# A change to a kernel

A Trainium2 kernel in Tile. Each change is traced through the code before it is run; then its result is given, and at the end why.

## The inputs

From the reference program:

~~~python
D_MODEL = 1024
BATCH = 1
SEQ = 2048
DEPTH = 1
HEAD_DIM = 64
ATTN_WIDTH = D_MODEL // 2
CONV_WIDTH = D_MODEL // 4
POOL_WIDTH = D_MODEL // 4
MIX_WIDTH = ATTN_WIDTH + CONV_WIDTH + POOL_WIDTH
N_Q_HEADS = ATTN_WIDTH // HEAD_DIM
N_KV_HEADS = 2
KV_WIDTH = N_KV_HEADS * HEAD_DIM
CONV_K = 3
POOL_WINDOWS = (2, 4, 8, 16)
POOL_GROUP = POOL_WIDTH // len(POOL_WINDOWS)
IN_WIDTH = ATTN_WIDTH + 2 * KV_WIDTH + 3 * CONV_WIDTH + POOL_WIDTH
D_FF = 4 * D_MODEL
WINDOW = 128
BLOCK = 128
N_BUCKETS = 32
MAX_DISTANCE = 128
EPS = 1e-6
NEG = -1e30
kernel_name = "hymba_style_conv_swa_pool_hybrid"
_drawn_inputs = setup_inputs
def setup_inputs(seed: int = 0) -> dict:
    key = jax.random.key(seed)
    ks = jax.random.split(key, 14)
    f32 = jnp.float32
    nrm = lambda k, shape, s: jax.random.normal(k, shape, f32) * s
    return {
        "x": nrm(ks[0], (BATCH, SEQ, D_MODEL), 1.0),
        "norm1": 1.0 + nrm(ks[1], (DEPTH, D_MODEL), 0.02),
        "w_in": nrm(ks[2], (DEPTH, D_MODEL, IN_WIDTH), D_MODEL ** -0.5),
        "conv_w": nrm(ks[3], (DEPTH, CONV_K, CONV_WIDTH), CONV_K ** -0.5),
        "sinks": nrm(ks[4], (DEPTH, N_Q_HEADS), 0.5),
        "pool_w": nrm(ks[5], (DEPTH, len(POOL_WINDOWS), POOL_GROUP, POOL_GROUP), POOL_GROUP ** -0.5),
        "pool_scale": 1.0 + nrm(ks[6], (DEPTH, POOL_WIDTH), 0.02),
        "w_out": nrm(ks[7], (DEPTH, MIX_WIDTH, D_MODEL), MIX_WIDTH ** -0.5),
        "norm2": 1.0 + nrm(ks[8], (DEPTH, D_MODEL), 0.02),
        "w1": nrm(ks[9], (DEPTH, D_MODEL, D_FF), D_MODEL ** -0.5),
        "w2": nrm(ks[10], (DEPTH, D_FF, D_MODEL), D_FF ** -0.5),
        "rel_bias": nrm(ks[11], (N_BUCKETS, N_Q_HEADS), 0.2),
        "final_norm": 1.0 + nrm(ks[12], (D_MODEL,), 0.02),
    }
def setup_inputs(seed=0):
    import zlib
    import numpy as np
    out = dict(_drawn_inputs(seed))
    spreads = {}
    factors = {'norm1': 3.039,
     'sinks': 64.0,
     'pool_scale': 30.387,
     'norm2': 13.27,
     'rel_bias': 3.468,
     'final_norm': 8.313}
    for name, (base, spread) in spreads.items():
        noise = np.random.default_rng([zlib.crc32(name.encode()), seed]).standard_normal(out[name].shape)
        drawn = base * np.exp(spread * noise) if base else spread * noise
        out[name] = __import__('jax').numpy.asarray(drawn.astype(out[name].dtype))
    for name, factor in factors.items():
        out[name] = (out[name] * factor).astype(out[name].dtype)
    return out
~~~

## The kernel

This version passes the check below.

~~~python
import math
from contextlib import ExitStack
import numpy as np
import concourse.bass as bass
import concourse.tile as tile
from concourse import mybir
from concourse._compat import with_exitstack
from concourse.masks import make_identity
F32 = mybir.dt.float32
F32R = mybir.dt.float32r
I32 = mybir.dt.int32
AF = mybir.ActivationFunctionType
ALU = mybir.AluOpType
AX = mybir.AxisListType
PSUM = bass.MemoryType.PSUM
DRAM = bass.MemoryType.DRAM
P = 128
D = 1024
KC = D // P
S = 2048
T = 512
NB = S // T
HD = 64
NH = 8
NKV = 2
DFF = 4096
NBUCKET = 32
MAXDIST = 128
WINDOW = 128
EPS = 1e-6
NEG = -1e30
POOL_WINDOWS = (2, 4, 8, 16)
ELEN = 384
PG1, PG2, PGF = 0, 8, 16
PCW = 24
PPS = 30
PIW = 32
PIC = 34
PSK = PIC + 32
NPAR = PSK + NH
IN_ORDER = (4, 5, 0, 1, 12, 13, 2, 3, 8, 10, 6, 9, 11, 7)
HALF = S // 2
NBK = HALF // T
FCH = 8
FPC = DFF // FCH // P
def f32(ap):
    return ap.bitcast(F32)
@with_exitstack
def tile_trunk(
    ctx: ExitStack,
    tc: tile.TileContext,
    xT: bass.AP,
    win: bass.AP,
    wout: bass.AP,
    w1: bass.AP,
    w2: bass.AP,
    par: bass.AP,
    rel: bass.AP,
    oneh: bass.AP,
    pw: bass.AP,
    outT: bass.AP,
):
    nc = tc.nc
    pe, act, dve, gp, sp = nc.tensor, nc.scalar, nc.vector, nc.gpsimd, nc.sync
    cst = ctx.enter_context(tc.tile_pool(name="cst", bufs=1, side="left"))
    wp = ctx.enter_context(tc.tile_pool(name="wp", bufs=2, side="left"))
    dr = ctx.enter_context(tc.tile_pool(name="dr", bufs=1, space=DRAM))
    def opened(name, **kw):
        st = ExitStack()
        return st.enter_context(tc.tile_pool(name=name, reuse_waits="tile", **kw)), st
    seq = []
    for b in range(NB):
        seq += [win[c] for c in IN_ORDER]
        seq += [wout[c] for c in range(KC)]
    for h in range(2):
        for c in range(FCH):
            seq.append(w1[c * FPC])
            if c:
                seq += [w2[c - 1, i] for i in range(4)]
            seq += [w1[c * FPC + f] for f in range(1, FPC)]
        seq += [w2[FCH - 1, i] for i in range(4)]
    raws, parts = [], []
    SPLIT_LEAD = 2
    pH = None
    def w_load():
        i = len(raws)
        if i < len(seq):
            t = wp.tile([P, D], F32, tag="raw", name=f"wr{i}", bufs=2)
            sp.dma_start(t, seq[i])
            raws.append(t)
    def w_split(eng=gp):
        i = len(parts)
        r = raws[i].rearrange("p (k c) -> p k c", k=KC)
        if i < len(seq) - 1:
            hi = wp.tile([P, KC, P], F32R, tag="whi", name=f"wh{i}", bufs=3)
            lo = wp.tile([P, KC, P], F32R, tag="wlo", name=f"wl{i}", bufs=3)
            act.copy(hi, r)
            eng.tensor_tensor(out=lo, in0=r, in1=f32(hi), op=ALU.subtract)
            parts.append(([hi[:, m] for m in range(KC)], [lo[:, m] for m in range(KC)]))
            return
        his, los = [], []
        for d in range(2):
            hi = pH.tile([P, FPC, P], F32R, tag=f"hh0_{d}", name=f"wh{i}_{d}")
            lo = pH.tile([P, FPC, P], F32R, tag=f"hl0_{d}", name=f"wl{i}_{d}")
            rd = r[:, d * FPC : (d + 1) * FPC]
            act.copy(hi, rd)
            eng.tensor_tensor(out=lo, in0=rd, in1=f32(hi), op=ALU.subtract)
            his += [hi[:, m] for m in range(FPC)]
            los += [lo[:, m] for m in range(FPC)]
        parts.append((his, los))
    used = [0]
    late = []
    def w_next(ahead=SPLIT_LEAD):
        i = used[0]
        used[0] += 1
        while len(parts) <= min(i + ahead, len(seq) - 1):
            while len(raws) <= min(len(parts) + 1, len(seq) - 1):
                w_load()
            w_split()
        flush()
        return parts[i]
    def flush():
        while late:
            late.pop(0)()
    def mm3(ps, hi, lo, xh, xl, first, last):
        pe.matmul(ps, hi, xh, start=first, stop=False)
        pe.matmul(ps, hi, xl, start=False, stop=False)
        pe.matmul(ps, lo, xh, start=False, stop=last)
    prm = cst.tile([P, NPAR], F32, name="prm")
    ident = cst.tile([P, P], F32, name="ident")
    ones = cst.tile([P, 1], F32, name="ones")
    rstd2 = cst.tile([P, S // P], F32, name="rstd2")
    x1s = [[dr.tile([P, T], F32, name=f"x1s_{b}_{k}") for k in range(KC)] for b in range(NB)]
    esc = dr.tile([NH, P, ELEN], F32, name="esc")
    pA, sA = opened("pA", bufs=1, side="right")
    pB, sB = opened("pB", bufs=1, side="left")
    ps_mm, s1 = opened("ps_mm", bufs=3, space=PSUM)
    ps_sc, s2 = opened("ps_sc", bufs=1, space=PSUM)
    ps_tr, s3 = opened("ps_tr", bufs=2, space=PSUM)
    ps_av, s4 = opened("ps_av", bufs=1, space=PSUM)
    def tmp(name):
        return pB.tile([P, T], F32, tag="tmp", name=name, bufs=4)
    def rstd_of(accs, r, psp, tag, name):
        n = accs[0].shape[-1] // P
        ps = psp.tile([P, T], F32, tag=tag, name=f"pst_{name}")
        for j in range(n):
            for m, acc in enumerate(accs):
                pe.matmul(
                    ps[:, j : j + 1], acc[:, j * P : (j + 1) * P], ones, start=(m == 0), stop=(m == len(accs) - 1)
                )
        v = cst.tile([P, 4], F32, tag="nv", name=f"nv_{name}", bufs=2)[:, :n]
        y = cst.tile([P, 4], F32, tag="ny", name=f"ny_{name}", bufs=2)[:, :n]
        t = cst.tile([P, 4], F32, tag="nt", name=f"nt_{name}", bufs=2)[:, :n]
        dve.tensor_scalar(out=v, in0=ps[:, :n], scalar1=EPS, scalar2=None, op0=ALU.add)
        dve.tensor_scalar(
            out=y.bitcast(I32), in0=v.bitcast(I32), scalar1=-0.5, scalar2=1597463007.0,
            op0=ALU.mult, op1=ALU.add,
        )
        dve.tensor_scalar(out=v, in0=v, scalar1=-0.5, scalar2=None, op0=ALU.mult)
        for it in range(3):
            dve.tensor_tensor(out=t, in0=y, in1=y, op=ALU.mult)
            dve.tensor_tensor(out=t, in0=t, in1=v, op=ALU.mult)
            dve.scalar_tensor_tensor(
                out=(r if it == 2 else y), in0=t, scalar=1.5, in1=y, op0=ALU.add, op1=ALU.mult
            )
    def bcast(r, out, psp, tag, name):
        n = r.shape[-1]
        ps = psp.tile([P, T], F32, tag=tag, name=f"pbc_{name}")
        for j in range(n):
            pe.matmul(ps[:, j * P : (j + 1) * P], r[:, j : j + 1].to_broadcast([P, P]), ident, start=True, stop=True)
        if out is None:
            return ps[:, : n * P]
        act.copy(out, ps[:, : n * P])
        return out
    xr, xhl, rbs, nacc = {}, {}, {}, {}
    def norm_load(b, k):
        t = pA.tile([P, T], F32, tag="xr", name=f"xr{b}_{k}", bufs=KC)
        sp.dma_start(t, xT[k * P : (k + 1) * P, b * T : (b + 1) * T])
        xr[b, k] = t
    def norm_square(b, k, eng):
        if k == 0:
            nacc[b] = pB.tile([P, T], F32, tag="acc", name=f"acc{b}")
            act.activation(nacc[b], xr[b, k], AF.Square)
            return
        sq = tmp(f"sq{b}_{k}")
        act.activation(sq, xr[b, k], AF.Square)
        eng.tensor_tensor(out=nacc[b], in0=nacc[b], in1=sq, op=ALU.add)
    nr = {}
    def norm_rstd(b):
        nr[b] = cst.tile([P, 4], F32, tag="nr", name=f"r1_{b}", bufs=2)
        rstd_of([nacc[b]], nr[b], ps_tr, "tr", f"n1_{b}")
    def norm_bcast(b):
        rbs[b] = pB.tile([P, T], F32, tag="rb", name=f"rb{b}")
        bcast(nr[b], rbs[b], ps_tr, "tr", f"n1_{b}")
    def norm_apply(b, k):
        if k == 0:
            xhl[b] = (
                pA.tile([P, KC, T], F32R, tag="xh", name=f"xh{b}"), pA.tile([P, KC, T], F32R, tag="xl", name=f"xl{b}")
            )
        xh, xl = xhl[b]
        g = prm[:, PG1 + k : PG1 + k + 1]
        if b == 0:
            act.activation(xh[:, k], xr[b, k], AF.Copy, scale=g)
            dve.scalar_tensor_tensor(
                out=xl[:, k], in0=xr[b, k], scalar=g, in1=f32(xh[:, k]), op0=ALU.mult, op1=ALU.subtract
            )
            return
        hf = tmp(f"hf{b}_{k}")
        dve.scalar_tensor_tensor(out=hf, in0=xr[b, k], scalar=g, in1=rbs[b], op0=ALU.mult, op1=ALU.mult)
        act.copy(xh[:, k], hf)
        dve.tensor_tensor(out=xl[:, k], in0=hf, in1=f32(xh[:, k]), op=ALU.subtract)
    dve.memset(ones, 1.0 / D)
    warm = cst.tile([P, 1], F32, name="warm")
    act.dma_start(prm, par)
    act.activation(warm, ones, AF.Exp)
    for k in range(KC):
        norm_load(0, k)
        if k in (0, 2, 4):
            w_load()
    make_identity(nc, ident)
    for k in range(KC + 2):
        if k < KC:
            norm_apply(0, k)
        if k in (0, 2, 4):
            w_split(dve)
        if k >= 2:
            norm_square(0, k - 2, gp)
    bias = pA.tile([P, NH, 2 * P], F32, name="bias")
    def build_bias():
        oh = pA.tile([P, ELEN], F32, tag="pth", name="oh", bufs=3)
        rl = pA.tile([P, NH], F32, name="rl")
        gp.memset(oh, 0.0)
        gp.memset(rl, 1.0)
        sp.dma_start(oh[0 : NBUCKET + 1], oneh)
        sp.dma_start(rl[0:NBUCKET], rel)
        ps = ps_tr.tile([P, T], F32, tag="tr", name="pse")
        pe.matmul(ps[:NH, :ELEN], rl, oh, start=True, stop=True)
        e = tmp("e8")
        act.copy(e[:NH, :ELEN], ps[:NH, :ELEN])
        sp.dma_start(esc[:], e[:NH, :ELEN].unsqueeze(1).to_broadcast([NH, P, ELEN]))
        full = esc[:]
        skew = bass.AP(full.tensor, full.offset + P - 1, [[ELEN - 1, P], [P * ELEN, NH], [1, 2 * P]])
        sp.dma_start(bias, skew)
    pwh = cst.tile([P, 2, P], F32R, name="pwh")
    pwl = cst.tile([P, 2, P], F32R, name="pwl")
    pwr = pA.tile([P, 2, P], F32, tag="ptl", name="pwr", bufs=3)
    gp.memset(pwr, 0.0)
    def load_pw():
        for g in range(4):
            o = (g % 2) * 64
            sp.dma_start(pwr[o : o + 64, g // 2, o : o + 64], pw[g])
    def build_pw():
        act.copy(pwh, pwr)
        dve.tensor_tensor(out=pwl, in0=pwr, in1=f32(pwh), op=ALU.subtract)
    Kd = pA.tile([P, 4, P + T], F32R, name="Kd")
    VV = pA.tile([P, 5, NKV, P], F32R, name="VV")
    uu = pB.tile([P, 2, 2 + T], F32, name="uu")
    pp = pB.tile([P, 2, 16 + T], F32, name="pp")
    mxh = pB.tile([P, KC, T], F32R, name="mxh")
    mxl = pB.tile([P, KC, T], F32R, name="mxl")
    gp.memset(uu[:, :, 0:2], 0.0)
    gp.memset(pp[:, :, 0:16], 0.0)
    first = {}
    def start_first(tiles):
        ws = [w_next(0) for _ in tiles]
        xh, xl = xhl[0]
        pss = [ps_mm.tile([P, T], F32, tag="mm", name=f"pj0_{i}") for i in tiles]
        for step in range(KC + 2 * len(tiles) - 2):
            for n, ((hi, lo), ps) in enumerate(zip(ws, pss)):
                k = step - 2 * n
                if 0 <= k < KC:
                    mm3(ps, hi[k], lo[k], xh[:, k], xl[:, k], k == 0, k == KC - 1)
        first.update(zip(tiles, pss))
    def proj(b, i, mid=None, bank=None):
        if b == 0 and i in first:
            ps = first[i]
        else:
            hi, lo = w_next()
            xh, xl = xhl[b]
            ps = ps_mm.tile([P, T], F32, tag="mm", name=f"pj{b}_{i}") if bank is None else bank
            for k in range(KC):
                if k == KC // 2 and mid:
                    mid()
                mm3(ps, hi[k], lo[k], xh[:, k], xl[:, k], k == 0, k == KC - 1)
        return ps
    def scaled(b, i, ps):
        if b:
            return ps
        z = pB.tile([P, T], F32, tag="xo", name=f"z{i}", bufs=2)
        dve.tensor_tensor(out=z, in0=ps, in1=rbs[0], op=ALU.mult)
        return z
    def do_k(b, ps):
        if b:
            gp.tensor_copy(Kd[:, :, 0:P], f32(Kd[:, :, T : T + P]))
        for g in range(NKV):
            o = g * 64
            act.copy(Kd[o : o + 64, 2 * g, P:], ps[o : o + 64])
            dve.tensor_tensor(
                out=Kd[o : o + 64, 2 * g + 1, P:], in0=ps[o : o + 64], in1=f32(Kd[o : o + 64, 2 * g, P:]),
                op=ALU.subtract,
            )
            z = 64 - o
            late.append(
                lambda o=o, z=z, g=g: sp.dma_start(
                    f32(Kd[z : z + 64, 2 * g : 2 * g + 2, P:]), f32(Kd[o : o + 64, 2 * g : 2 * g + 2, P:])
                )
            )
    def do_v(b, ps):
        vt = ps
        if b:
            vt = tmp(f"vt{b}")
            act.copy(vt, ps)
            gp.tensor_copy(VV[:, 0], f32(VV[:, 4]))
        pt = ps_tr.tile([P, T], F32, tag="tr", name=f"pvt{b}")
        for j in range(4):
            pe.transpose(pt[:, j * P : (j + 1) * P], vt[:, j * P : (j + 1) * P], ident)
        pt = pt.rearrange("p (j g d) -> p j g d", j=4, g=NKV)
        for g in range(NKV):
            hi, lo = VV[:, 1:5, g, g * HD : (g + 1) * HD], VV[:, 1:5, g, (1 - g) * HD : (2 - g) * HD]
            act.copy(hi, pt[:, :, g])
            dve.tensor_tensor(out=lo, in0=pt[:, :, g], in1=f32(hi), op=ALU.subtract)
    Q = {}
    def do_q(b, i, ps):
        q = pA.tile([P, 2, T], F32R, tag=f"q{i}", name=f"q{b}_{i}")
        ql = tmp(f"ql{b}_{i}")
        for a in range(2):
            o = a * 64
            act.copy(q[o : o + 64, a], ps[o : o + 64])
            dve.tensor_tensor(
                out=ql[o : o + 64].bitcast(F32R), in0=ps[o : o + 64], in1=f32(q[o : o + 64, a]), op=ALU.subtract
            )
            z = 64 - o
            late.append(lambda o=o, z=z, a=a: sp.dma_start(f32(q[z : z + 64, a]), ql[o : o + 64]))
        Q[b, i] = q
    def att_scores(b, j, g):
        k0 = P if (b == 0 and j == 0) else 0
        n = 2 * P - k0
        sc = ps_sc.tile([P, 4, 2 * P], F32, tag="sc", name=f"sc{b}_{j}_{g}")
        for m in range(4):
            q = Q[b, 2 * g + m // 2]
            w = q[:, m % 2, j * P : (j + 1) * P]
            c = j * P + k0
            pe.matmul(sc[:, m, k0:], w, Kd[:, 2 * g, c : c + n], start=True, stop=False)
            pe.matmul(sc[:, m, k0:], w, Kd[:, 2 * g + 1, c : c + n], start=False, stop=True)
        s = pA.tile([P, 4, 2 * P + 1], F32, tag="s", name=f"s{b}_{j}_{g}", bufs=2)
        gp.tensor_copy(s[:, :, 2 * P], prm[:, PSK + 4 * g : PSK + 4 * g + 4])
        dve.scalar_tensor_tensor(
            out=s[:, :, k0 : 2 * P], in0=sc[:, :, k0:], scalar=1.0 / math.sqrt(HD),
            in1=bias[:, 4 * g : 4 * g + 4, k0:], op0=ALU.mult, op1=ALU.add,
        )
        nm = cst.tile([P, 4], F32, tag="nm", name=f"nm{b}_{j}_{g}", bufs=2)
        den = cst.tile([P, 4], F32, tag="den", name=f"den{b}_{j}_{g}", bufs=2)
        rd = cst.tile([P, 4], F32, tag="rd", name=f"rd{b}_{j}_{g}", bufs=2)
        dve.tensor_reduce(out=nm, in_=s[:, :, k0:], op=ALU.max, axis=AX.X, negate=True)
        for m in range(4):
            act.activation(
                s[:, m, k0:], s[:, m, k0:], AF.Exp, bias=nm[:, m : m + 1], accum_out=den[:, m : m + 1]
            )
        dve.reciprocal(out=rd, in_=den)
        dve.tensor_tensor(
            out=s[:, :, k0 : 2 * P], in0=s[:, :, k0 : 2 * P], in1=rd.unsqueeze(2).to_broadcast([P, 4, n]), op=ALU.mult
        )
        return b, j, g, s
    def att_trans(b, j, g, s):
        pts = []
        for kh in range(1 if (b == 0 and j == 0) else 0, 2):
            ps = ps_tr.tile([P, T], F32, tag="tr", name=f"pt{b}_{j}_{g}_{kh}")
            for m in range(4):
                pe.transpose(ps[:, m * P : (m + 1) * P], s[:, m, kh * P : (kh + 1) * P], ident)
            ph = pA.tile([P, T], F32R, tag="pth", name=f"pth{b}_{j}_{g}_{kh}", bufs=3)
            pl = pA.tile([P, T], F32R, tag="ptl", name=f"ptl{b}_{j}_{g}_{kh}", bufs=3)
            act.copy(ph, ps)
            dve.tensor_tensor(out=pl, in0=ps, in1=f32(ph), op=ALU.subtract)
            pts.append((kh, ph, pl))
        return b, j, g, pts
    def att_av(b, j, g, pts):
        av = ps_av.tile([P, T], F32, tag="av", name=f"av{b}_{j}_{g}")
        for n, (kh, ph, pl) in enumerate(pts):
            pe.matmul(av, VV[:, j + kh, g], ph, start=(n == 0), stop=False)
            pe.matmul(av, VV[:, j + kh, g], pl, start=False, stop=(n == len(pts) - 1))
        return b, j, g, av
    def att_out(b, j, g, av, eng):
        rows, other = slice(g * HD, (g + 1) * HD), slice((1 - g) * HD, (2 - g) * HD)
        o = tmp(f"ao{b}_{j}_{g}")[rows]
        act.copy(o, av[other])
        dve.tensor_tensor(out=o, in0=av[rows], in1=o, op=ALU.add)
        o = o.rearrange("p (m q) -> p m q", m=4)
        hi = mxh[rows, 0:4, j * P : (j + 1) * P]
        lo = mxl[rows, 0:4, j * P : (j + 1) * P]
        act.copy(hi, o)
        eng.tensor_tensor(out=lo, in0=o, in1=f32(hi), op=ALU.subtract)
    ct = {}
    def do_C(b, i, ps):
        ct[i] = tmp(f"ct{b}_{i}")
        act.copy(ct[i], ps)
    def do_hc(b, i, ps):
        if b:
            gp.tensor_copy(uu[:, i, 0:2], uu[:, i, T : T + 2])
        dve.tensor_tensor(out=uu[:, i, 2:], in0=ps, in1=ct[i], op=ALU.mult)
        y = pB.tile([P, T], F32, tag="cy", name=f"cy{b}_{i}", bufs=1)
        w = [prm[:, PCW + 3 * i + n : PCW + 3 * i + n + 1] for n in range(3)]
        act.activation(y, uu[:, i, 2 : 2 + T], AF.Copy, scale=w[2])
        for n in (1, 0):
            dve.scalar_tensor_tensor(
                out=y, in0=uu[:, i, n : n + T], scalar=w[n], in1=y, op0=ALU.mult, op1=ALU.add
            )
        ct["y", i] = y
    def do_B(b, i, ps):
        o = tmp(f"bo{b}_{i}")
        dve.tensor_tensor(out=o, in0=ps, in1=ct["y", i], op=ALU.mult)
        act.copy(mxh[:, 4 + i], o)
        dve.tensor_tensor(out=mxl[:, 4 + i], in0=o, in1=f32(mxh[:, 4 + i]), op=ALU.subtract)
    def do_p(b, i, ps):
        if b:
            gp.tensor_copy(pp[:, i, 0:16], pp[:, i, T : T + 16])
        act.copy(pp[:, i, 16:], ps)
        x = pp[:, i]
        def add(o, src, rows, lo, sh, dst0=0):
            gp.tensor_tensor(
                out=o[rows, lo:], in0=src[rows, lo:], in1=src[rows, lo - sh : 16 + T - sh], op=ALU.add
            )
        a = pB.tile([P, 16 + T], F32, tag="ps0", name=f"ps0{b}_{i}", bufs=1)
        c = pB.tile([P, 16 + T], F32, tag="ps1", name=f"ps1{b}_{i}", bufs=1)
        up, dn, al = slice(0, 64), slice(64, 128), slice(0, 128)
        if i == 0:
            add(c, x, up, 16, 1)
            add(a, x, dn, 14, 1)
            add(c, a, dn, 16, 2)
        else:
            add(a, x, al, 2, 1)
            add(c, a, al, 4, 2)
            add(a, c, al, 8, 4)
            add(c, a, dn, 16, 8)
        ct["s", i] = ((up, c), (dn, c)) if i == 0 else ((up, a), (dn, c))
    def do_pool(b, i):
        o = tmp(f"po{b}_{i}")
        x = pp[:, i]
        for rows, c in ct["s", i]:
            dve.scalar_tensor_tensor(
                out=o[rows], in0=c[rows, 16:], scalar=prm[rows, PIW + i : PIW + i + 1], in1=x[rows, 16:],
                op0=ALU.mult, op1=ALU.subtract,
            )
            if b == 0:
                ic = prm[rows, PIC + 16 * i : PIC + 16 * i + 16]
                dve.tensor_tensor(out=o[rows, 0:16], in0=c[rows, 16:32], in1=ic, op=ALU.mult)
                dve.tensor_tensor(out=o[rows, 0:16], in0=o[rows, 0:16], in1=x[rows, 16:32], op=ALU.subtract)
        oh = tmp(f"poh{b}_{i}").bitcast(F32R)
        ol = tmp(f"pol{b}_{i}").bitcast(F32R)
        act.copy(oh, o)
        dve.tensor_tensor(out=ol, in0=o, in1=f32(oh), op=ALU.subtract)
        ct["p", i] = (oh, ol)
    def do_pmix(b, i):
        oh, ol = ct["p", i]
        ps = ps_tr.tile([P, T], F32, tag="tr", name=f"ppm{b}_{i}")
        mm3(ps, pwh[:, i], pwl[:, i], oh, ol, True, True)
        sc = prm[:, PPS + i : PPS + i + 1]
        act.activation(mxh[:, 6 + i], ps, AF.Copy, scale=sc)
        dve.scalar_tensor_tensor(
            out=mxl[:, 6 + i], in0=ps, scalar=sc, in1=f32(mxh[:, 6 + i]), op0=ALU.mult, op1=ALU.subtract
        )
    acc2 = {}
    def out_proj(b, c):
        hi, lo = w_next()
        xo = pB.tile([P, T], F32, tag="xo", name=f"xo{b}_{c}", bufs=2)
        sp.dma_start(xo, xT[c * P : (c + 1) * P, b * T : (b + 1) * T])
        ps = ps_mm.tile([P, T], F32, tag="mm", name=f"po{b}_{c}")
        for n, k in enumerate((6, 7, 4, 5, 0, 1, 2, 3)):
            mm3(ps, hi[k], lo[k], mxh[:, k], mxl[:, k], n == 0, n == KC - 1)
        dve.tensor_tensor(out=xo, in0=ps, in1=xo, op=ALU.add)
        late.append(lambda: sp.dma_start(x1s[b][c], xo))
        if c == 0:
            acc2[b] = cst.tile([P, T], F32, tag="acc2", name=f"acc2_{b}")
            act.activation(acc2[b], xo, AF.Square)
        else:
            sq = tmp(f"sr{b}_{c}")
            act.activation(sq, xo, AF.Square)
            gp.tensor_tensor(out=acc2[b], in0=acc2[b], in1=sq, op=ALU.add)
    rb2 = {}
    def norm2_bcast(h, n, psp, tag):
        b = h * NBK + n
        rb2[b] = pH.tile([P, T], F32, tag="rb", name=f"rb2_{b}", bufs=2)
        bcast(rstd2[:, 4 * b : 4 * b + 4], rb2[b], psp, tag, f"n2_{b}")
    hh, hl = {}, {}
    def norm2_apply(h, k, n):
        b = h * NBK + n
        xx = pH.tile([P, T], F32, tag="xx", name=f"xx{b}_{k}", bufs=3)
        sp.dma_start(xx, x1s[b][k])
        hf = pH.tile([P, T], F32, tag="hf", name=f"hg{b}_{k}", bufs=2)
        dve.scalar_tensor_tensor(
            out=hf, in0=xx, scalar=prm[:, PG2 + k : PG2 + k + 1], in1=rb2[b], op0=ALU.mult, op1=ALU.mult
        )
        a = pH.tile([P, T], F32R, tag=f"hh{k}_{n}", name=f"hh{b}_{k}")
        l = pH.tile([P, T], F32R, tag=f"hl{k}_{n}", name=f"hl{b}_{k}")
        act.copy(a, hf)
        dve.tensor_tensor(out=l, in0=hf, in1=f32(a), op=ALU.subtract)
        hh[h, k, n], hl[h, k, n] = a, l
    units = [(j, g) for g in range(NKV) for j in range(4)]
    evac = {4: do_k, 5: do_v}
    for i in range(4):
        evac[i] = lambda b, ps, i=i: do_q(b, i, ps)
    for i in range(2):
        evac[6 + i] = lambda b, ps, i=i: do_B(b, i, ps)
        evac[8 + i] = lambda b, ps, i=i: do_C(b, i, ps)
        evac[10 + i] = lambda b, ps, i=i: do_hc(b, i, ps)
        evac[12 + i] = lambda b, ps, i=i: do_p(b, i, ps)
    NPRE = 4
    for b in range(NB):
        if b == 0:
            start_first(IN_ORDER[:3])
            load_pw()
            norm_rstd(0)
            build_bias()
            bank = ps_sc.tile([P, 2, T], F32, tag="sc", name="pj0_q")
            first[IN_ORDER[3]] = proj(0, IN_ORDER[3], bank=bank[:, 0])
            norm_bcast(0)
            build_pw()
        for i in IN_ORDER[:NPRE]:
            ps = proj(b, i)
            evac[i](b, scaled(b, i, ps))
        if b:
            rstd_of([acc2[b - 1]], rstd2[:, 4 * b - 4 : 4 * b], ps_tr, "tr", f"n2_{b - 1}")
        st1, st2 = {}, {}
        for n, i in enumerate(IN_ORDER[NPRE:]):
            if n < KC and b + 1 < NB:
                norm_load(b + 1, n)
            def mid(n=n):
                if n >= 2:
                    st2[n] = att_trans(*st1.pop(n - 2))
            ps = proj(b, i, mid)
            if n >= 2:
                av = att_av(*st2.pop(n))
            if n == 9:
                att_out(*av, dve)
            evac[i](b, scaled(b, i, ps))
            if 2 <= n < 9:
                att_out(*av, gp)
            if n < 8:
                st1[n] = att_scores(b, *units[n])
            if n == 2:
                do_pool(b, 0)
            elif n == 4:
                do_pool(b, 1)
                do_pmix(b, 0)
            elif n == 6:
                do_pmix(b, 1)
            if n >= 2 and b + 1 < NB:
                norm_square(b + 1, n - 2, gp)
        if b + 1 == NB:
            sA.close()
            pH, sH = opened("pH", bufs=1, side="right")
        for c in range(KC):
            if b + 1 < NB:
                if c == 2:
                    norm_rstd(b + 1)
                elif c == 3:
                    norm_bcast(b + 1)
                if c > 3:
                    for k in range(2 * c - 8, 2 * c - 6):
                        norm_apply(b + 1, k)
            else:
                if c == 0:
                    norm2_bcast(0, 0, ps_tr, "tr")
                    norm2_bcast(0, 1, ps_tr, "tr")
                norm2_apply(0, c, 0)
                norm2_apply(0, c, 1)
            out_proj(b, c)
    flush()
    for st in (sB, s4, s3, s2, s1):
        st.close()
    pY, sY = opened("pY", bufs=1, side="left")
    ps1, t1 = opened("ps1", bufs=2, space=PSUM)
    ps2, t2 = opened("ps2", bufs=2, space=PSUM)
    def tm2(name):
        return pY.tile([P, T], F32, tag="tm", name=name, bufs=5)
    hid = {}
    both = range(NBK)
    def mlp1(h, c, f):
        hi, lo = w_next()
        ps = [ps1.tile([P, T], F32, tag=f"a{n}", name=f"m{h}_{c}_{f}_{n}") for n in range(NBK)]
        for k in range(KC):
            for n in range(NBK):
                mm3(ps[n], hi[k], lo[k], hh[h, k, n], hl[h, k, n], k == 0, k == KC - 1)
        th = pY.tile([P, HALF], F32R, tag="th", name=f"th{h}_{c}_{f}", bufs=5)
        tl = pY.tile([P, HALF], F32R, tag="tl", name=f"tl{h}_{c}_{f}", bufs=5)
        for n in range(NBK):
            o = slice(n * T, (n + 1) * T)
            r = tm2(f"r{h}_{c}_{f}_{n}")
            act.activation(r, ps[n], AF.Relu)
            dve.tensor_tensor(out=r, in0=r, in1=r, op=ALU.mult)
            act.copy(th[:, o], r)
            dve.tensor_tensor(out=tl[:, o], in0=r, in1=f32(th[:, o]), op=ALU.subtract)
        hid[c, f] = (th, tl)
    def mlp2(h, c, y, after=lambda k: None):
        for i in range(4):
            hi, lo = w_next()
            for d in range(2):
                k = 2 * i + d
                ps = [ps2.tile([P, T], F32, tag=f"b{n}", name=f"o{h}_{c}_{k}_{n}") for n in both]
                for f in range(FPC):
                    th, tl = hid[c, f]
                    m = d * FPC + f
                    for n in both:
                        o = slice(n * T, (n + 1) * T)
                        mm3(ps[n], hi[m], lo[m], th[:, o], tl[:, o], f == 0, f == FPC - 1)
                for n in both:
                    dve.tensor_tensor(out=y[k, n], in0=ps[n], in1=y[k, n], op=ALU.add)
                after(k)
    def mlp2_last(c, ws, t0, w, y, after):
        n, off, o = t0 // T, t0 % T, slice(t0, t0 + w)
        for k in range(KC):
            hi, lo = ws[k // 2]
            ps = ps2.tile([P, T], F32, tag=f"b{n}", name=f"ol{t0}_{k}")[:, :w]
            for f in range(FPC):
                th, tl = hid[c, f]
                m = k % 2 * FPC + f
                mm3(ps, hi[m], lo[m], th[:, o], tl[:, o], f == 0, f == FPC - 1)
            yk = y[k, n][:, off : off + w]
            dve.tensor_tensor(out=yk, in0=ps, in1=yk, op=ALU.add)
            after(k)
    acc3, r3, rb3 = {}, {}, {}
    def final_square(t0, w, k, y):
        n, o = t0 % HALF // T, t0 % T
        yk = y[k, n][:, o : o + w]
        if k == 0:
            a = pY.tile([P, T], F32, tag="acc", name=f"acc3_{t0}", bufs=2)[:, :w]
            act.activation(a, yk, AF.Square)
            acc3[t0] = [a]
            return
        sq = tm2(f"sf{t0}_{k}")[:, :w]
        act.activation(sq, yk, AF.Square)
        if k < KC - 1:
            a = acc3[t0][0]
            gp.tensor_tensor(out=a, in0=a, in1=sq, op=ALU.add)
        else:
            acc3[t0].append(sq)
    def final_rstd(t0, w):
        r3[t0] = cst.tile([P, 4], F32, tag="nr3", name=f"r3_{t0}", bufs=2)[:, : w // P]
        rstd_of(acc3[t0], r3[t0], ps2, f"b{t0 // T % 2}", f"n3_{t0}")
    def final_bcast(t0, w, copy=True):
        out = pY.tile([P, T], F32, tag="rb", name=f"rb3_{t0}", bufs=2)[:, :w] if copy else None
        rb3[t0] = bcast(r3[t0], out, ps2, f"b{t0 // T % 2}", f"n3_{t0}")
    def final_apply(t0, w, k, y, m=1):
        n, off = t0 % HALF // T, t0 % T
        o = tm2(f"of{t0}_{k}")[:, : m * w].rearrange("p (m w) -> p m w", m=m)
        for j in range(m):
            dve.scalar_tensor_tensor(
                out=o[:, j], in0=y[k + j, n][:, off : off + w], scalar=prm[:, PGF + k + j : PGF + k + j + 1],
                in1=rb3[t0], op0=ALU.mult, op1=ALU.mult,
            )
        dst = outT[k * P : (k + m) * P, t0 : t0 + w].rearrange("(m p) w -> p m w", p=P)
        sp.dma_start(dst, o)
    def y_load(h, k, n):
        t = pY.tile([P, T], F32, tag=f"y{k}_{n}", name=f"y{h}_{k}_{n}")
        sp.dma_start(t, x1s[h * NBK + n][k])
        return t
    y0 = {(k, n): y_load(0, k, n) for k in range(KC) for n in both}
    y1 = {}
    for c in range(FCH):
        mlp1(0, c, 0)
        if c:
            mlp2(0, c - 1, y0)
        for f in range(1, FPC):
            mlp1(0, c, f)
            if c == 0 and f == 1:
                b = NB - 1
                rstd_of([acc2[b]], rstd2[:, 4 * b : 4 * b + 4], ps2, "b0", f"n2_{b}")
    for n in both:
        norm2_bcast(1, n, ps2, f"b{n}")
    def between(k):
        for n in both:
            final_square(n * T, T, k, y0)
            norm2_apply(1, k, n)
    mlp2(0, FCH - 1, y0, between)
    todo = [(k, n) for n in both for k in range(KC)]
    for c in range(FCH):
        mlp1(1, c, 0)
        if c == 0:
            for n in both:
                final_rstd(n * T, T)
        else:
            mlp2(1, c - 1, y1)
        for f in range(1, FPC):
            if c == 0:
                if f == 1:
                    for n in both:
                        final_bcast(n * T, T)
                for k, n in todo[(f - 1) * 6 : f * 6]:
                    final_apply(n * T, T, k, y0)
                    y1[k, n] = y_load(1, k, n)
            mlp1(1, c, f)
    ws = [w_next(0) for _ in range(4)]
    groups = [(0, T), (T, T // 2), (T + T // 2, T // 2)]
    for m, (t0, w) in enumerate(groups):
        def after(k, m=m, t0=t0, w=w):
            final_square(HALF + t0, w, k, y1)
            if m:
                p0, pw_ = groups[m - 1]
                p0 += HALF
                if k == 1:
                    final_rstd(p0, pw_)
                elif k == 3:
                    final_bcast(p0, pw_)
                elif k > 3:
                    for kk in range(2 * k - 8, 2 * k - 6, T // pw_):
                        final_apply(p0, pw_, kk, y1, T // pw_)
        mlp2_last(FCH - 1, ws, t0, w, y1, after)
    p0, pw_ = HALF + groups[-1][0], groups[-1][1]
    final_rstd(p0, pw_)
    final_bcast(p0, pw_, copy=False)
    for k in range(0, KC, 2):
        final_apply(p0, pw_, k, y1, 2)
    for st in (t2, t1, sY, sH):
        st.close()
def _one_hot():
    oh = np.zeros((NBUCKET + 1, ELEN), np.float32)
    half = NBUCKET // 2
    for n in range(ELEN):
        dist = 2 * P - 1 - n
        if 0 <= dist < WINDOW:
            d = dist
            if dist >= half:
                d = half + int(math.log(dist / half) / math.log(MAXDIST / half) * (NBUCKET - half))
            oh[min(d, NBUCKET - 1), n] = 1.0
        else:
            oh[NBUCKET, n] = NEG
    return oh
def _params(norm1, norm2, final_norm, conv_w, pool_scale, sinks):
    par = np.zeros((P, NPAR), np.float32)
    for col, g in ((PG1, norm1[0]), (PG2, norm2[0]), (PGF, final_norm)):
        par[:, col : col + KC] = g.reshape(KC, P).T
    par[:, PCW : PCW + 6] = conv_w[0].reshape(3, 2, P).transpose(2, 1, 0).reshape(P, 6)
    par[:, PPS : PPS + 2] = pool_scale[0].reshape(2, P).T
    par[:, PSK : PSK + NH] = sinks[0]
    for i in range(2):
        for a in range(2):
            w = POOL_WINDOWS[2 * i + a]
            rows = slice(64 * a, 64 * a + 64)
            par[rows, PIW + i] = 1.0 / w
            par[rows, PIC + 16 * i : PIC + 16 * i + 16] = 1.0 / np.minimum(np.arange(16) + 1, w)
    return par
def _col_tiles(w):
    r, c = w.shape
    return w.reshape(r // P, P, c // P, P).transpose(2, 1, 0, 3).reshape(c // P, P, r)
_OUT = ("out_0_dram", (D, S), "float32")
def kernel(**inputs):
    import concourse.bacc as _bacc
    from concourse.bass_utils import run_bass_kernel_spmd as _run
    a = {k: np.asarray(v) for k, v in inputs.items()}
    w2 = a["w2"][0].reshape(FCH, FPC, P, 4, 2, P).transpose(0, 3, 2, 4, 1, 5)
    wo = a["w_out"][0]
    wo = np.concatenate([wo[: NH * HD].reshape(NKV, NH // NKV, HD, D).transpose(1, 0, 2, 3).reshape(-1, D), wo[NH * HD :]])
    host = {
        "xT": a["x"][0].T,
        "win": _col_tiles(a["w_in"][0]),
        "wout": _col_tiles(wo),
        "w1": _col_tiles(a["w1"][0]),
        "w2": w2.reshape(FCH, 4, P, D),
        "par": _params(a["norm1"], a["norm2"], a["final_norm"], a["conv_w"], a["pool_scale"], a["sinks"]),
        "rel": a["rel_bias"],
        "oneh": _one_hot(),
        "pw": a["pool_w"][0],
    }
    nc = _bacc.Bacc("TRN2", target_bir_lowering=False, num_devices=1)
    arrays, args = {}, []
    for name, v in host.items():
        v = np.ascontiguousarray(v)
        arrays[f"in_{name}_dram"] = v
        args.append(nc.dram_tensor(f"in_{name}_dram", v.shape, mybir.dt.from_np(v.dtype), kind="ExternalInput").ap())
    args.append(nc.dram_tensor(_OUT[0], _OUT[1], F32, kind="ExternalOutput").ap())
    with tile.TileContext(nc, schedule_with_timeline_sim=True) as tc:
        tile_trunk(tc, *args)
    r = _run(nc, [arrays], core_ids=[0])
    return np.ascontiguousarray(r.results[0][_OUT[0]].T)[None]
~~~

## The check

Each version is built for the chip and then run in the instruction-level simulator with its race detector on. The run must end, and the outputs must be finite and agree with the reference within bounds. A version can fail by a data race, a semaphore race, a deadlock, NaN or inf, wrong values, a read of memory that it has not written, or a refusal by the build. The simulator fills memory that was never written with NaN and refuses most reads of bytes that still belong to an earlier tile. Tile gives a tile its slot at its first write; tiles of one tag take their slots in the order in which the code first writes them, while other ready work may be reordered; a deadlock over slots is found when the kernel is built. The race detector takes semaphore waits and drains, with what follows from them, as order. Queue order serves between TensorE's matmuls and transposes, except in the row-tile case below; on another engine it does not order a compute instruction's write after an earlier compute instruction's read, whatever the distance. It also counts as data races, when nothing orders them, two engines on one PSUM bank and 32-partition quadrant, reads included; two matmuls from different row tiles of one tiling mode into one bank and quadrant; and two Pool instructions in which different Q7 cores both read or both write the same 16 partitions, the cores being counted from each operand's start partition. A wait on an engine's compute instruction covers its earlier compute instructions. Most reads of SBUF or PSUM bytes last written under another tensor's name are refused, padding included.

## Change 1, to the kernel above

~~~diff
--- before.py
+++ after.py
@@ -38,7 +38,7 @@
 PIC = 34
 PSK = PIC + 32
 NPAR = PSK + NH
-IN_ORDER = (4, 5, 0, 1, 12, 13, 2, 3, 8, 10, 6, 9, 11, 7)
+IN_ORDER = (4, 0, 1, 5, 2, 3, 12, 13, 8, 10, 6, 9, 11, 7)
 HALF = S // 2
 NBK = HALF // T
 FCH = 8
@@ -274,6 +274,7 @@
     def proj(b, i, mid=None, bank=None):
         if b == 0 and i in first:
             ps = first[i]
+            flush()
         else:
             hi, lo = w_next()
             xh, xl = xhl[b]
@@ -409,7 +410,7 @@
         o = tmp(f"bo{b}_{i}")
         dve.tensor_tensor(out=o, in0=ps, in1=ct["y", i], op=ALU.mult)
         act.copy(mxh[:, 4 + i], o)
-        dve.tensor_tensor(out=mxl[:, 4 + i], in0=o, in1=f32(mxh[:, 4 + i]), op=ALU.subtract)
+        gp.tensor_tensor(out=mxl[:, 4 + i], in0=o, in1=f32(mxh[:, 4 + i]), op=ALU.subtract)
     def do_p(b, i, ps):
         if b:
             gp.tensor_copy(pp[:, i, 0:16], pp[:, i, T : T + 16])
@@ -447,7 +448,7 @@
         oh = tmp(f"poh{b}_{i}").bitcast(F32R)
         ol = tmp(f"pol{b}_{i}").bitcast(F32R)
         act.copy(oh, o)
-        dve.tensor_tensor(out=ol, in0=o, in1=f32(oh), op=ALU.subtract)
+        gp.tensor_tensor(out=ol, in0=o, in1=f32(oh), op=ALU.subtract)
         ct["p", i] = (oh, ol)
     def do_pmix(b, i):
         oh, ol = ct["p", i]
@@ -503,7 +504,7 @@
         evac[8 + i] = lambda b, ps, i=i: do_C(b, i, ps)
         evac[10 + i] = lambda b, ps, i=i: do_hc(b, i, ps)
         evac[12 + i] = lambda b, ps, i=i: do_p(b, i, ps)
-    NPRE = 4
+    NPRE = 3
     for b in range(NB):
         if b == 0:
             start_first(IN_ORDER[:3])
@@ -524,26 +525,24 @@
             if n < KC and b + 1 < NB:
                 norm_load(b + 1, n)
             def mid(n=n):
-                if n >= 2:
+                if 2 <= n < 10:
                     st2[n] = att_trans(*st1.pop(n - 2))
             ps = proj(b, i, mid)
-            if n >= 2:
+            if 2 <= n < 10:
                 av = att_av(*st2.pop(n))
-            if n == 9:
-                att_out(*av, dve)
             evac[i](b, scaled(b, i, ps))
-            if 2 <= n < 9:
+            if 2 <= n < 10:
                 att_out(*av, gp)
             if n < 8:
                 st1[n] = att_scores(b, *units[n])
-            if n == 2:
+            if n == 5:
                 do_pool(b, 0)
-            elif n == 4:
+            elif n == 7:
                 do_pool(b, 1)
                 do_pmix(b, 0)
-            elif n == 6:
+            elif n == 9:
                 do_pmix(b, 1)
-            if n >= 2 and b + 1 < NB:
+            if 2 <= n < 10 and b + 1 < NB:
                 norm_square(b + 1, n - 2, gp)
         if b + 1 == NB:
             sA.close()
~~~

### Trace

1. The hunks in order.
   - `IN_ORDER` becomes (4,0,1,5,2,3,12,13,8,10,6,9,11,7). It drives `seq`, `start_first`, and the order of evacuations.
   - `proj` gains `flush()` on the `first` branch, which moves late DMAs of Kd, q and ql.
   - `do_B`: the subtract into `mxl[:, 4 + i]` goes from VectorE to Pool.
   - `do_pool`: the subtract into `ol` (tag "tmp") goes to Pool.
   - `NPRE` goes from 4 to 3, so the main loop has 11 trips, n=0..10.
   - Attention guards become `2 <= n < 10`, and the n=9 `att_out` goes to Pool. `do_pool`/`do_pmix` move to n=5, 7, 9. `norm_square` is bounded by n<10.

2. Weight order. `seq` is built from `[win[c] for c in IN_ORDER]`. Use order in block 0 is 4,0,1 (`start_first`), then 5 (`bank`), then 2,3,12,13,8,10,6,9,11,7. Both follow the tuple, and blocks 1..3 call `w_next` once per entry. Each of 0..13 except the duplicates-free check appears once: 14 entries, 14 distinct values. Tile and weight stay paired.

3. Does block 0 consume the fourth projection safely? `bank` is a [P,2,T] tile of tag "sc" (4 KiB, two banks, bufs=1). Now `first[5]` is read at n=0 rather than in the pre loop. At n=0 `scaled(0, 5, ps)` copies it times `rbs[0]` into z, and only later in that trip does `att_scores(0,0,0)` first write `sc`. Between the two no other "sc" tile is written. The slot is released by the z read, which needs `norm_bcast(0)`, already issued. `do_v` then transposes z.

4. Are late DMAs issued before the scores that read them? Block 0: `do_k` queues two, flushed on `proj(0,0)` by the new line; `do_q(0)` is flushed on `proj(0,1)`; `do_q(1)` on `proj(0,5)` at n=0. `att_scores(0,0,0)` comes after and reads `Q[0,0]`, `Q[0,1]` and Kd, all complete in code order. Without the flush the n=0 scores would have met the unfilled halves of q1; the line supplies that. In later blocks `w_next` flushes. Q2 (n=1) is flushed at n=2, Q3 (n=2) at n=3; the first g=1 unit is n=4. No unwritten half is read.

5. V. `att_av` first runs at n=2; `do_v` writes VV[:,1:5] at n=0. For b>=1 it copies VV[:,4] to VV[:,0]; the last reader of the previous VV is `att_av` at n=9 of the previous block. VV[:,0] is not read in block 0 for j=0 because kh starts at 1. That holds.

6. Attention trip counts. `st1` is filled for n=0..7, popped by `mid` at n=2..9 and used at n=2..9; n=10 does none. In block 0 the `first` branch skips `mid`, but only at n=0, where it is empty anyway. `norm_square` k=n-2 covers 0..7, and `norm_load` covers n=0..7.

7. Conv and pool order. Trips: n=0 V, 1 Q2, 2 Q3, 3 p0, 4 p1, 5 C0, 6 hc0, 7 B0, 8 C1, 9 hc1, 10 B1. C precedes hc precedes B for each i. `cy` (bufs=1): y0 is live n=6..7, y1 n=9..10, so they do not overlap.

8. "ps0"/"ps1" have one slot. Could `do_p(1)` at n=4 wait for ever on c of `do_p(0)`, read by `do_pool(0)` at n=5? Its last readers are VectorE instructions of `do_pool(0)`, which need p0, `pp[:,0]` and a tmp slot, none of them produced by `do_p(1)`. Pool work such as the n=5 `att_out` can be ready while c1 waits, and other ready work may be reordered. The old order had the same distance of one trip (n=1, n=2). No cycle of dependence appears.

9. "tmp" has four slots; count them. n=5: ct0 stays live, ao5 dies with `att_out`, then o0, oh0, ol0: ct0+o0+oh0+ol0 = 4, which fits. o0 dies when `ol` is written, and sq takes its place. n=6: hc0 frees ct0; ao6 and sq rotate. n=7: bo and ao7 die; oh0, ol0, o1, oh1 fill four slots and ol1 makes five. Is that a deadlock? `do_pmix(b, 0)` is later in code, but its matmuls read only oh0, ol0 and pw, and need a "tr" slot whose earlier holders are freed by copies into pth/ptl. Those are freed by `att_av`, whose bank is freed by an ao tile earlier in tmp order than ol1. So the pmix can run and release oh0 and ol0. n=8: oh1, ol1, ct1 plus one rotating slot for ao8 then sq. n=9: hc1 frees ct1, then ao9, pmix1, sq. Progress exists at each point. In the pre loop and n=0..2, at most a ql, vt and ao are live.

10. Are the new Pool operands legal? `do_B` reads tmp `o` and mxh in SBUF and writes mxl; `do_pool` reads o, oh and writes ol. None is in PSUM, which the Trainium skill bars to GpSimd. F32R outputs by Pool already occur in `w_split`. Dtypes and full 128-partition shapes match.

11. Could the moved Pool instructions race by core? Four `att_out` subtracts in each block (n=6 to 9) start at partition 64 next to 128-partition ones such as ol1 and the n=10 `do_B`. Consumers across engines (mxl to `out_proj`, ol to `do_pmix`) are tile dependencies and get waits. The Trainium skill warns that consecutive Pool instructions are no barrier. `do_B` at n=10 waits on bo's VectorE multiply and ScalarE copy; whether those follow the n=9 Pool subtract is not stated by the lines. Similar unlike-start pairs (g=1 `att_out` then the sink copy, or `norm_square`) were issued before at n=6 to 8, but that alone does not prove this pair ordered. A residual doubt stays open.

12. End of the loop. `sA.close()` comes after n=10; the last pA readers are the n=10 projection and n=9 attention. `out_proj` reads mxh/mxl rows 5 last written at n=10, a tracked dependency. Block reuse of acc2 via `rstd_of` after three pre tiles only shifts its place.

13. Weighing. Values, slot counts and late copies close. The riskiest new accesses are ol1 with five tmp tiles wanted, closed by the independent pmix0, and q1's halves at n=0, closed by the new `flush()`. The Pool core pairing is the only remaining possibility. The forecast is that the version passes.

Verdict before the run: it passes the check (chance of passing: 80 in 100).

### Result

The version passed the check.

## Why change 1 passed

A near version read memory that it had not written, or went out of bounds:

~~~text
RuntimeError: Attempt to read data for sbuf tensor q0_0_388 (id: 68) accessed memory that's partially uninitialized
~~~

From that version to this one:

~~~diff
--- before.py
+++ after.py
@@ -275,4 +275,5 @@
         if b == 0 and i in first:
             ps = first[i]
+            flush()
         else:
             hi, lo = w_next()
~~~

Block 0's first four projections, now `4, 0, 1, 5`, are all entries of `first`, and with `NPRE = 3` the fourth is evacuated at n=0, the trip that also issues `att_scores(0, 0, 0)`. In `proj` the `first` branch calls no `w_next()`, so without `+            flush()` nothing empties `late` by then: six copies are still queued, two each for Kd, q0 and q1. They fill the other 64 partitions of every plane. The first score matmul uses `q[:, m % 2, ...]` of `Q[0, 0]` across all 128 partitions.

The near version differs only by that line, and its message names `q0_0` as "partially uninitialized", the first operand of that matmul. With the line, `proj(0, 0)` issues Kd's copies, `proj(0, 1)` those of q0 and `proj(0, 5)` those of q1, all before the scores in code order, and Tile adds the waits.

In the kernel before the change, the n=0 projection was tile 12, outside `first`, so its `w_next()` called `flush()` before the scores. The deciding rule comes from the code and the message: a deferred write that has not been issued gives its reader no dependency.

The trace in hindsight. The forecast was right, and step 4 decided it: it found the new `flush()` and ran it for Kd, q0 and q1. Its consequence was understated: "unfilled halves of q1" should be Kd, q0 and q1, six queued copies, and the run stopped at q0; step 13 repeats "q1's halves". The tmp count of step 9 recounts correctly: oh0, ol0, o1 and oh1 fill four slots, and `do_pmix(b, 0)` releases two without needing another tmp. Step 11 left the Pool core pairing open; the pass shows that the simulator's detector reported no such race in this build, which settles nothing about the chip. Step 8's one-trip distance is right.

To carry over. When a reorder moves a reader nearer to writers kept in a deferred list, trace every path that should empty the list, including a branch that skips the usual call, up to the first read.
